# A change to a kernel

A Trainium2 kernel in raw Bass. Each change is traced through the code before it is run; then its result is given, and at the end why.

## The inputs

From the reference program:

~~~python
D_MODEL = 1024
BATCH = 1
SEQ = 512
DEPTH = 1
CHUNK = 64
EPS = 1e-6
SSM_WIDTH = 512
SSM_GROUP = 16
SSM_GROUPS = SSM_WIDTH // SSM_GROUP
SSM_STATE = 64
DT_MIN = 1e-3
DT_MAX = 1e-1
ATT_HEADS = 8
HEAD_DIM = 128
ATT_WIDTH = ATT_HEADS * HEAD_DIM
Q_BLOCK = 128
N_BRANCHES = 2
IN_SPLITS = (
    SSM_WIDTH,
    SSM_WIDTH + ATT_WIDTH,
    SSM_WIDTH + 2 * ATT_WIDTH,
    SSM_WIDTH + 3 * ATT_WIDTH,
    SSM_WIDTH + 3 * ATT_WIDTH + ATT_HEADS,
    SSM_WIDTH + 3 * ATT_WIDTH + ATT_HEADS + D_MODEL,
)
IN_COLS = SSM_WIDTH + 3 * ATT_WIDTH + ATT_HEADS + N_BRANCHES * D_MODEL
PEER_HEADS = 8
PEER_KEYS = 128
PEER_EXPERTS = PEER_KEYS * PEER_KEYS
PEER_QUERY = 256
PEER_HALF = PEER_QUERY // 2
PEER_TOPK = 16
TOKEN_BLOCK = 128
DEPTH_2 = 2
ROPE_THETA = 10000.0
NORM_EPS = 1e-6
A_HEADS = 8
A_NOPE = 64
A_ROPE = 32
A_KV_RANK = 128
A_V_DIM = 64
A_SCALE = (A_NOPE + A_ROPE) ** -0.5
IDX_HEADS = 8
IDX_DIM = 64
TOPK_MAX = 256
B_HEADS = 4
B_QK_DIM = 64
C_HEADS = 16
def setup_inputs(seed=0):
    out = dict(first_inputs(seed))
    for name, value in second_inputs(seed + 1).items():
        if name != "x":
            out[name + "_2"] = value
    return out
def setup_inputs(seed=0):
    import zlib
    import numpy as np
    out = dict(_drawn_inputs(seed))
    spreads = {}
    factors = {'mix_norm_g': 4.815,
     'ssm_a_re': 64.0,
     'ssm_a_im': 3.64,
     'ssm_log_step': 3.778,
     'ssm_b_re': 4.8,
     'ssm_b_im': 4.864,
     'ssm_c_re': 4.852,
     'ssm_c_im': 4.911,
     'q_norm_g': 8.0,
     'k_norm_g': 8.0,
     'ffn_norm_g': 6.378,
     'norm_mix_2': 4.899,
     'norm_ffn_2': 5.333,
     'norm_final_2': 8.112,
     'ev_kv_gain_2': 8.0,
     'ev_lambda_2': 4.304,
     'ev_subln_2': 22.32,
     'od_cmp_pe_2': 12.622}
    for name, (base, spread) in spreads.items():
        noise = np.random.default_rng([zlib.crc32(name.encode()), seed]).standard_normal(out[name].shape)
        drawn = base * np.exp(spread * noise) if base else spread * noise
        out[name] = __import__('jax').numpy.asarray(drawn.astype(out[name].dtype))
    for name, factor in factors.items():
        out[name] = (out[name] * factor).astype(out[name].dtype)
    return out
~~~

## The kernel

This version passes the check below. Parts that the changes do not touch are left out, as marked.

~~~python
import math
from collections import namedtuple
from contextlib import ExitStack, nullcontext
import numpy as np
import concourse.bass as bass
from concourse import mybir
F32 = mybir.dt.float32
BF16 = mybir.dt.bfloat16
F32R = mybir.dt.float32r
U32 = mybir.dt.uint32
ALU = mybir.AluOpType
ACT = mybir.ActivationFunctionType
# ... lines 13 to 24 left out
FOX_H = 8
# ... lines 26 to 28 left out
DIFF_H = 4
# ... lines 30 to 82 left out
def spin(c, bank, n):
    for _ in range(n):
        c.nc.tensor.matmul(c.ps[:, bank, :], c.mask_ident[:, :], c.mask_causal[:, :].unsqueeze(1).to_broadcast([P, TT, P]), start=True, stop=True)
# ... lines 86 to 103 left out
        self.ps = ctx.enter_context(nc.psum_tensor("ps", [P, 8, T], F32))
# ... lines 105 to 129 left out
        self.core, self.used = core, core.used
# ... lines 131 to 139 left out
        self.core.used = self.used
# ... lines 141 to 193 left out
class Feed:
# ... lines 195 to 209 left out
    def act_tile(self, act, i, b):
        c = self.c
        n, column = self.of_tile(i, b)
        x = tile_of(c.xT, i, self.tiles, b)
        act.wait_ge(self.gains_in, 16)
        if self.split:
            c.nc.scalar.activation(rounded(tile_of(c.h.high, i, self.tiles, b)), x, ACT.Identity, scale=c.gains[column]).then_inc(self.high, 1)
        hold(act, self.summed, n + 1, c.act_tick)
        c.nc.scalar.activation(self.squares[:, b % self.ring, :], x, ACT.Square).then_inc(self.squared, 1)
        if not self.split:
            hold(act, self.squared, n + 1, c.act_tick)
            c.nc.scalar.activation(tile_of(self.plain, i, self.tiles, b), x, ACT.Identity, scale=c.gains[column]).then_inc(self.high, 1)
    def dve_tile(self, dve, i, b):
        c = self.c
        n, column = self.of_tile(i, b)
        if self.split:
            dve.wait_ge(self.gains_in, 16)
            dve.wait_ge(self.high, n + 1)
            c.nc.vector.scalar_tensor_tensor(rounded(tile_of(c.h.low, i, self.tiles, b)), tile_of(c.xT, i, self.tiles, b), c.gains[column],
                                             tile_of(c.h.high, i, self.tiles, b), ALU.mult, ALU.subtract).then_inc(self.low, 1)
# ... lines 230 to 329 left out
Programs = namedtuple("Programs", "sync gpsimd tensor scalar vector slots_free tile_free")
def project(c, w, evacuate, rhs=None, ahead=None, whole=None, before={}, after={}, norm=None, between={}, unrolled=(), alternate=False, ctx=None, **more):
    with c.stage() if ctx is None else nullcontext(ctx) as ctx:
        one = projection(c, ctx, w, evacuate, rhs, ahead, whole, before, after, norm, between, unrolled, alternate, **more)
# ... lines 334 to 371 left out
def projection(c, ctx, w, evacuate, rhs=None, ahead=None, whole=None, before={}, after={}, norm=None, between={}, unrolled=(), alternate=False,
               behind=None, wait_x=None, first_bank=0, own_halves=False, behind_tile={}, tail=None, ahead_by_dve=False, followed=False):
# ... lines 374 to 379 left out
    if per_turn > 2 and (behind is None or own_halves):
# ... lines 381 to 397 left out
    def pieces(eng, name, body, last):
        at = 0
        for stop in sorted(between):
            turn_loop(eng, body, at, stop)
            if name in between[stop]:
                between[stop][name](eng)
# ... lines 404 to 447 left out
    def tensor(pe):
        if behind is None:
# ... lines 450 to 455 left out
        def body(i):
            for b in range(per_turn):
                part, bank = b % parts, first_bank + b // parts + (per_turn // parts * (i % 2) if alternate else 0)
# ... lines 459 to 462 left out
                for k in range(w.kt[b]):
# ... lines 464 to 470 left out
                    mm = product(nc, c.ps[:, bank, :], w_high[:, k, :], w_low[:, k, :],
# ... lines 472 to 474 left out
                if isinstance(i, int) and (i, b) in behind_tile:
                    behind_tile[i, b](pe)
# ... lines 477 to 487 left out
        if tail is not None:
            bank, n = tail
            pe.wait_ge(bank_free, freed(turns, 0))
            spin(c, bank, n)
    def scalar(act):
        if behind is not None:
            act.sem_inc(mm_done, per_turn)
        def split(i, b):
            if behind is not None and isinstance(i, int) and i == 0:
                behind.slots_free(act)
# ... lines 498 to 579 left out
    def slots_free(act):
        act.wait_ge(mm_done, freed(turns, per_turn - 1))
    def tile_free(pe, b):
        pe.wait_ge(bank_free, freed(turns, b))
    return Programs(sync, gpsimd, tensor, scalar, vector, slots_free, tile_free)
# ... lines 585 to 591 left out
def tile_of(buf, i, per_turn, b):
    return buf[:, i * per_turn + b, :]
def project_copy(c, w, dest, ahead=None, before={}, after={}, norm=None, between={}, **more):
    nc = c.nc
    def act(eng, i, wait_tile, bank_free, split):
        for b in range(w.per_turn):
            wait_tile(b)
            nc.scalar.activation(tile_of(dest, i, w.per_turn, b), c.ps[:, b, :], ACT.Copy).then_inc(bank_free, 1)
            split(b)
    project(c, w, {"act": act}, ahead=ahead, before=before, after=after, norm=norm, between=between, **more)
def project_scaled(c, w, dest, ahead=None, before={}, behind_tile={}):
# ... lines 603 to 611 left out
    project(c, w, {"act": act, "dve": dve}, ahead=ahead, before=before, behind_tile=behind_tile, tail=(0, 8))
def project_add(c, w, dest, rhs, whole=None, ahead=None, before={}, next_gain=None, plain=None, first=None, ctx=None, ready=None, first_bank=0):
# ... lines 614 to 617 left out
    with c.stage() if ctx is None else nullcontext(ctx) as ctx:
        feed = None if next_gain is None else Feed(c, ctx, next_gain, tiles, plain)
        def dve(eng, i, wait_tile, bank_free):
            for b in range(tiles):
                wait_tile(b)
                d = tile_of(dest, i, tiles, b)
# ... lines 624 to 638 left out
        if first is None or next_gain is not None:
            how["tail"] = (6, 16)
        how.update(rhs=rhs, ahead=ahead, whole=whole, unrolled=unrolled if alternate or first is None else "all", alternate=alternate)
        if first is None:
            project(c, w, ctx=ctx, **how)
        else:
            project_in_turn(c, first, projection(c, ctx, w, behind=first, wait_x=ready, first_bank=first_bank, **how))
def project_swiglu(c, ctx, w, dest, ahead):
# ... lines 647 to 650 left out
    def act(eng, i, wait_tile, bank_free, split):
        for j in range(2):
# ... lines 653 to 656 left out
            high_half(nc, tile_of(dest.high, i, 2, j), gate[:, j, :]).then_inc(dest_high, 1)
            split(2 * j + 1)
    def dve(eng, i, wait_tile, bank_free):
        v = nc.vector
        for j in range(2):
# ... lines 662 to 673 left out
            low_half(v, tile_of(dest.low, i, 2, j), gate[:, j, :], tile_of(dest.high, i, 2, j)).then_inc(dest_low, 1)
# ... lines 675 to 680 left out
    return projection(c, ctx, w, {"act": act, "dve": dve}, ahead=ahead, before={"act": late.root, "dve": invert}, between={1: {}}, behind_tile={(0, 0): late.sum},
                      after={"dve": lambda eng: eng.wait_ge(dest_low, 2 * w.turns + 2)}), ready
def project_rope(c, w, tables, scales, dest, ahead=None, before={}, after={}, beside=None, unturned=None):
    with c.stage() as ctx:
        project_in_turn(c, rotation(c, ctx, w, tables, scales, dest, ahead, before, after, beside, unturned))
def rotation(c, ctx, w, tables, scales, dest, ahead=None, before={}, after={}, beside=None, unturned=None, dims=None, inside={}, **more):
# ... lines 687 to 715 left out
    def dve(eng, i, wait_tile, bank_free):
        for b in range(per_turn):
# ... lines 718 to 730 left out
            if beside is not None:
                beside(eng, i * per_turn + b)
    return projection(c, ctx, w, {"act": act, "pe": pe, "dve": dve}, ahead=ahead, before=before, after=after,
                      unrolled=("all" if unturned is not None else () if beside is None else ("dve",)), **more)
# ... lines 735 to 794 left out
def project_rows(c, w, beside={}, ahead=None, late=None, added=None):
# ... lines 796 to 809 left out
    with nc.Block() as block:
        @block.sync
        def _(sp):
            if "sp" in beside:
                beside["sp"](sp)
# ... lines 815 to 823 left out
            if "sp_last" in beside:
                beside["sp_last"](sp)
# ... lines 826 to 839 left out
        def _(pe):
            if added is not None:
                added.turn(pe)
            for j in range(n_chunks):
                pe.wait_ge(low, j + 1)
                for t in range(TT):
# ... lines 846 to 856 left out
                    if "pe" in beside:
                        beside["pe"](pe, TT * j + t)
        @block.scalar
        def _(act):
# ... lines 861 to 879 left out
            if "act_first" in beside:
                beside["act_first"](act)
            for j in range(n_chunks):
                for t in range(TT):
# ... lines 884 to 891 left out
                    if "act" in beside:
                        beside["act"](act, TT * j + t)
# ... lines 894 to 900 left out
        def _(dve):
# ... lines 902 to 905 left out
            if "dve" in beside:
                beside["dve"](dve)
# ... lines 908 to 923 left out
def store_normed(c, gained, out):
    nc = c.nc
    with c.stage() as ctx:
# ... lines 927 to 930 left out
        bank = lambda t, h: (2 * t + h) % 6
        with nc.Block() as block:
            @block.tensor
            def _(pe):
                late.sum(pe)
                for t in range(TT):
                    for h in range(2):
                        if t == TT - 1:
                            pe.wait_ge(copied[h], 1)
                        for k in range(4):
                            tr = nc.tensor.transpose(c.ps[:, bank(t, h), k * P:(k + 1) * P], gained[:, 4 * h + k, t * P:(t + 1) * P], c.ident[:, :])
                        tr.then_inc(transposed, 1)
            @block.scalar
            def _(act):
                late.root(act)
                late.wait(act)
                for t in range(TT):
                    act.wait_ge(transposed, 2 * t + 1)
                    nc.scalar.activation(rows[:, t, 0:T], c.ps[:, bank(t, 0), :], ACT.Identity, scale=c.rstd_rows[:, t:t + 1]).then_inc(copied[0], 1)
            @block.vector
            def _(dve):
                late.invert(dve)
                late.wait(dve)
                for t in range(TT):
                    dve.wait_ge(transposed, 2 * t + 2)
                    nc.vector.tensor_scalar(rows[:, t, T:D], c.ps[:, bank(t, 1), :], c.rstd_rows[:, t:t + 1], None, ALU.mult).then_inc(copied[1], 1)
# ... lines 957 to 963 left out
def attention(c, turns, units, scale, staging, sinks, lag=3, whole=None):
    nc = c.nc
    steps = [(u, t) for u in range(len(units)) for t in range(TT)]
    n_steps, n_units, n_sinks = len(steps), len(units), len(sinks)
# ... lines 968 to 974 left out
    with c.stage() as ctx:
# ... lines 976 to 997 left out
        with nc.Block() as block:
# ... lines 999 to 1014 left out
            def _(pe):
                def score(i, s):
                    u, t = steps[s]
# ... lines 1018 to 1025 left out
                    w, bank = width[t], s_banks[s % len(s_banks)]
                    out, q = c.ps[:, bank, 0:w], slice(t * P, (t + 1) * P)
# ... lines 1028 to 1039 left out
                    else:
                        mm = nc.tensor.matmul(c.ps[:, bank, w - P:w], c.mask_ident[:, :], c.mask_causal[:, :], start=False, stop=True)
                    mm.then_inc(scored, 1)
                def transposes(i, s):
                    u, t = steps[s]
# ... lines 1045 to 1077 left out
            def move(eng, i, s, sem, copy):
                u, t = steps[s]
# ... lines 1080 to 1085 left out
            def _(act):
# ... lines 1087 to 1094 left out
                def body(i):
                    split(0)
                    split(1)
                    for s in range(n_steps + lag):
                        if 0 < s < n_steps and steps[s][1] == 0:
                            split(steps[s][0] + 1)
                        if s < n_steps:
                            u, t = steps[s]
# ... lines 1103 to 1108 left out
                        if s >= lag:
                            u, t = steps[s - lag]
# ... lines 1111 to 1118 left out
            def _(dve):
                def body(i):
                    def normalise(s):
                        u, t = steps[s]
# ... lines 1123 to 1133 left out
                    for s in range(n_steps + lag):
                        if s < n_steps:
                            u, t = steps[s]
# ... lines 1137 to 1147 left out
                        if s >= lag and steps[s - lag][1] in dve_tiles:
                            move(dve, i, s - lag, pt_dve, nc.vector.tensor_copy)
                loop(dve, body)
def paired_attention(c, pairs, beside=None, spare=None):
    nc = c.nc
    n_pairs = len(pairs)
    steps = [(p, t) for p in range(n_pairs) for t in range(TT)]
    n_steps = len(steps)
# ... lines 1156 to 1164 left out
    moves = [(s, which, engine) for s, (p, t) in enumerate(steps) for which, engine in kinds[t]]
    of_step = lambda s: [g for g, m in enumerate(moves) if m[0] == s]
    up_to = lambda s: sum(len(kinds[t]) for _, t in steps[:s + 1])
    normed_by = lambda engine, s: sum(on_dve(t, a) == (engine == "dve") for _, t in steps[:s + 1] for a in range(2))
    read_before = lambda p: sum(pair["sink"] is not None for pair in pairs[:p])
    with c.stage() as ctx:
# ... lines 1171 to 1176 left out
        def wait_moved(eng, last, engine=None):
# ... lines 1178 to 1181 left out
        def move(eng, g, sem, copy):
            s, which, _ = moves[g]
            p, t = steps[s]
# ... lines 1185 to 1190 left out
        with nc.Block() as block:
            @block.tensor
            def _(pe):
                def score(s):
                    p, t = steps[s]
# ... lines 1196 to 1209 left out
                def turn(s):
                    p, t = steps[s]
# ... lines 1212 to 1237 left out
                for s in range(n_steps + lag):
                    if s < n_steps:
                        score(s)
                    if s >= lag:
                        p, t = steps[s - lag]
# ... lines 1243 to 1248 left out
            def _(act):
# ... lines 1250 to 1253 left out
                for s in range(n_steps + lag):
                    if s < n_steps:
                        p, t = steps[s]
# ... lines 1257 to 1262 left out
                    if s >= lag:
                        p, t = steps[s - lag]
# ... lines 1265 to 1272 left out
            def _(pool):
                for s, (p, t) in enumerate(steps):
# ... lines 1275 to 1280 left out
            def _(dve):
                v = nc.vector
                def normalise(s):
                    p, t = steps[s]
# ... lines 1285 to 1299 left out
                def mix(s):
                    p, t = steps[s]
# ... lines 1302 to 1306 left out
                for s in range(n_steps + lag):
                    if s < n_steps:
                        p, t = steps[s]
# ... lines 1310 to 1320 left out
                    if beside is not None and s < n_steps:
                        beside(dve, s)
# ... lines 1323 to 1400 left out
def fox_attention(c, w_rows, f_bias, q_gain, k_gain, qkT, ahead, load_y):
    nc = c.nc
    with c.stage() as ctx:
# ... lines 1404 to 1424 left out
        head_norm_beside_rows(c, w_rows, qkT, gains, ahead, load_gains, spread_gains, forget, load_y)
        def head(s):
            return dict(q=qkT[:, s, :], k=lambda i: qkT[:, s + FOX_H, :], v=lambda j: v[:, j, s * P:(s + 1) * P], mask=None, slots=[],
                        ones=rounded(c.ones[0:2, :]), bias=lambda i: rounded(cum_rows[:, s, :]), out=c.ps[:, 7, :], sum=c.ps[:, 7, :], first=True, last=True)
        attention(c, 1, [head(s) for s in range(FOX_H)], 1.0, {}, {s: (lambda i, s=s: qkT[:, s, :]) for s in range(FOX_H)},
                  whole=lambda u: qkT[:, u::FOX_H, :])
# ... lines 1431 to 1485 left out
        self.S = [ctx.sbuf(n, [P, PAIRS, SPANS]) for n in ("s_re", "s_im")]
# ... lines 1487 to 1494 left out
def ssm(c, A, w_u, w_qk, ahead, qkT, ygT, y_dram):
    with c.stage() as ctx:
        tables = SsmTables(ctx, ygT)
        entry(c, A, tables, w_u, w_qk, qkT)
        scan(c, tables, w_qk, ahead, qkT, ygT, y_dram)
# ... lines 1500 to 1557 left out
def entry(c, A, tb, w_u, w_qk, room):
    nc = c.nc
    with c.stage() as ctx:
# ... lines 1561 to 1572 left out
        given, steps = spare[:, 0:3 * P].rearrange("j (x n) -> j x n", n=P), spare[:, 3 * P:3 * P + 2]
# ... lines 1574 to 1576 left out
        def load_first(sp):
# ... lines 1578 to 1581 left out
            sp.dma_start(steps[:, :], A["ssm_log_step"][0].rearrange("(j two) -> j two", two=2)).then_inc(param_in, 16)
# ... lines 1583 to 1617 left out
        def parameters(dve):
# ... lines 1619 to 1626 left out
            v.tensor_copy(given[:, 2, :].rearrange("j (two s) -> j two s", two=2), steps[:, :].unsqueeze(2).to_broadcast([PAIRS, 2, SSM_S])).then_inc(expanded, 1)
# ... lines 1628 to 1718 left out
        def move(act, groups):
            for n in groups:
                act.wait_ge(turned, n + 1)
                bank = c.ps[:, 4 + n % 4, :]
                if n < KD:
                    nc.scalar.activation(c.xT[:, n, :], bank, ACT.Copy).then_inc(moved, 1)
                else:
                    x = n - KD
                    view = bank.rearrange("p (t q two h) -> p two t q h", t=SSM_T, two=2, h=SSM_H)
# ... lines 1728 to 1753 left out
def scan(c, tb, w_qk, ahead, qkT, ygT, y_dram):
    nc = c.nc
    with c.stage() as ctx:
# ... lines 1757 to 1887 left out
        project_copy(c, w_qk, qkT, ahead, ctx=ctx, ahead_by_dve=True, tail=(6, 12), before={"sp": load_u, "dve": sweeps}, after={"sp": lambda sp: sp.wait_ge(y_saved, 16 * 4)},
                     between={1: {"pe": fill, "act": move}, 4: {"act": band}, 6: {"pe": outputs, "act": gelus}})
def merge(c, A, ygT, yg_in, attT, weights, ahead):
    nc = c.nc
    w_merge, w_out = weights
    with c.stage() as ctx:
# ... lines 1894 to 1911 left out
        def act(eng, i, wait_tile, bank_free, split):
# ... lines 1913 to 1920 left out
            high_half(nc, tile_of(mixed_halves.high, i, 1, 0), mixed[:, :]).then_inc(mixed_high, 1)
        def dve(eng, i, wait_tile, bank_free):
            eng.wait_ge(bank_free, i * 4 + (4 + 2))
            nc.vector.tensor_tensor(part[:, 0, :], sig[:, 1, :], tile_of(attT, i, 1, 0), ALU.mult).then_inc(parted, 1)
# ... lines 1925 to 1932 left out
            low_half(nc.vector, tile_of(mixed_halves.low, i, 1, 0), mixed[:, :], tile_of(mixed_halves.high, i, 1, 0)).then_inc(mixed_low, 1)
# ... lines 1934 to 1951 left out
def first_mix(c, A, ahead):
# ... lines 1953 to 1957 left out
    with c.stage() as ctx:
        ygT = ctx.sbuf("ygT", [P, SSM_T, T])
        qkT = ctx.sbuf("qkT", [P, 2 * FOX_H, T])
        yg_in = ctx.sem("yg_in")
        y_dram = c.nc.dram_tensor("y_phases", (P, SSM_G, SPANS), F32).ap()
        ssm(c, A, w_u, w_qk, w_rows, qkT, ygT, y_dram)
# ... lines 1964 to 1968 left out
        fox_attention(c, w_rows, A["fox_forget_bias"][0], A["q_norm_g"][0], A["k_norm_g"][0], qkT, w_merge, load_y)
        merge(c, A, ygT, yg_in, qkT, (w_merge, w_out), ahead)
# ... lines 1971 to 2109 left out
def peer_scores(c, w_query, gain, sub_keys, route, room, ahead):
    nc = c.nc
    per_turn = w_query.per_turn
    with c.stage() as ctx:
# ... lines 2114 to 2139 left out
        def score(pe, i, b, bank_free):
            pe.wait_ge(copied, i * per_turn + (b + 1))
            pe.sem_inc(bank_free, 1)
            for t in range(TT):
                mm = nc.tensor.matmul(c.ps[:, 4 + b, t * P:(t + 1) * P], query[:, b, t * P:(t + 1) * P], tile_of(keysT, i, per_turn, b), start=True, stop=True)
# ... lines 2145 to 2186 left out
class Route:
# ... lines 2188 to 2202 left out
        self.both = ctx.sbuf("both", [P, 3, SLOTS], U32)
# ... lines 2204 to 2240 left out
    def experts(self, step, dve, t, between=None):
# ... lines 2242 to 2256 left out
        if between is not None:
            between(0)
# ... lines 2259 to 2269 left out
        if between is not None:
            between(1)
# ... lines 2272 to 2525 left out
def peer_experts(c, uT, uv, route, h_row, ring, room, opening, next_gain, ahead):
# ... lines 2527 to 2544 left out
    with c.stage() as ctx:
# ... lines 2546 to 2570 left out
        with nc.Block() as block:
# ... lines 2572 to 2624 left out
            def _(pe):
# ... lines 2626 to 2639 left out
                for bank in range(2 * DENSE):
                    mm = nc.tensor.matmul(c.ps[:, bank, :], c.mask_ident[:, :], c.mask_causal[:, 0:1].to_broadcast([P, T]), start=True, stop=True)
# ... lines 2642 to 2801 left out
EV = dict(nope=0, rope=512, ckv=768, krope=896, iq=928, ik=1440, iw=1504, qb=1512, kb=2024, vb=2536)
def even_weights(A):
# ... lines 2804 to 2808 left out
    def shared(i, b):
# ... lines 2810 to 2813 left out
    return dict(rows=rows, qk=columns(w_in, 2, 4, EV["qb"]), shared=Weights(2, 4, shared), nope=columns(w_in, 1, 4, EV["nope"]),
                out=columns(A["ev_w_out"][0], 2, 4))
def even_mix(c, A, w, ahead, oT):
    nc = c.nc
    w_in = A["ev_w_in"][0]
    with c.stage() as ctx:
# ... lines 2820 to 2827 left out
        with c.stage() as choosing:
# ... lines 2829 to 2837 left out
            with c.stage() as scoring:
                w["rows"].buffers = [ckv, iw, vb]
                with c.stage() as norming:
                    added = AddRows(c, norming, by_rows(oT), [score[:, t, :] for t in range(TT)] + [knT[:, t, :] for t in range(TT)])
                    project_rows(c, w["rows"], {"sp": lambda sp: (rope.load(sp), lam.load(sp), up.load(sp)), "pe": added.widen, "dve": lambda dve: rope.scale(dve, added)}, w["shared"],
                                 added, added)
                iqT = oT[:, 0:DSA_H // 2, :]
                qkT = scoring.sbuf("qkT", [P, 2 * DIFF_H, T])
# ... lines 2846 to 2853 left out
                shared = rotation(c, rotating, w["shared"], lambda i, b: angles[4 * i + b], lambda i, b: scales[4 * i + b], lambda i, b: dests[4 * i + b], w["qk"],
                                  latents_before, unturned=len(dests), dims=[64 if of is tables[64] else 32 for of in angles], inside=inside, followed=True)
                indexed = index_scores(c, rotating, iqT, ikT, iw, score, best, left, up, oT[:, 4:8, :], shared)
                search = differential(c, w, tables[64], vb, oT, lam, score, best, left, add_mask, qkT, rotating, shared, indexed)
            qnT = oT[:, 0:DSA_H // 2, :]
            with c.stage() as norming:
# ... lines 2860 to 2863 left out
                project_scaled(c, w["nope"], qnT, w["out"], before=subln, behind_tile=sums)
        def pair(j):
            half = lambda b: slice(64 * b, 64 * b + 64)
            rows = lambda b: slice(32 * (2 * (j % 2) + b), 32 * (2 * (j % 2) + b) + 32)
            return dict(scores=lambda b: [(qnT[half(b), j, :], knT[half(b), j, :]), (qrT[rows(b), j // 2, :], krope[rows(b), :])],
                        mask=lambda t: add_mask[:, t, 0:P * (t + 1)], v=lambda b, x: values[:, x, (2 * j + b) * 64:(2 * j + b) * 64 + 64], gate=None,
                        out=lambda b: c.ps[half(b), 7, :], first=True, last=True, sink=oT[:, j, :])
        paired_attention(c, [pair(j) for j in range(DSA_H // 2)])
        o_halves = c.halves(ctx, "o", [P, KD, T])
        project_add(c, w["out"], c.xT, o_halves, oT, ahead, next_gain=A["norm_ffn"][0])
class Lambda:
    def __init__(self, c, ctx, given):
        self.c, self.given = c, given
        self.lam, self.both, self.dots = (ctx.sbuf(n, shape) for n, shape in (("lam", [P, 4, 64]), ("both", [P, 2, 64]), ("dots", [P, 2])))
        self.minus, self.of_turn = ctx.sbuf("minus", [P, 1]), ctx.sbuf("of_turn", [P, 2])
        self.lam_in, self.dotted, self.exped = ctx.sem("lam_in"), ctx.sem("dotted"), ctx.sem("exped")
    def load(self, sp):
        sp.dma_start(self.lam[:, :, :], self.given.partition_broadcast(P)).then_inc(self.lam_in, 16)
    def dve(self, dve):
        v = self.c.nc.vector
        step = Chain(dve, self.c.dve_step)
        step.mark(v.memset(self.of_turn[:, 0:1], 64 ** -0.5))
        step.mark(v.memset(self.of_turn[:, 1:2], 1.0))
        dve.wait_ge(self.lam_in, 16)
        step(v.tensor_tensor(self.both[:, :, :], self.lam[:, 0::2, :], self.lam[:, 1::2, :], ALU.mult))
        v.tensor_reduce(self.dots[:, :], self.both[:, :, :], AX.X, ALU.add).then_inc(self.dotted, 1)
        dve.wait_ge(self.exped, 1)
        step(v.scalar_tensor_tensor(self.minus[:, :], self.dots[:, 1:2], -LAM_INIT, self.dots[:, 0:1], ALU.add, ALU.subtract))
    def act(self, act):
        act.wait_ge(self.dotted, 1)
        self.c.nc.scalar.activation(self.dots[:, :], self.dots[:, :], ACT.Exp).then_inc(self.exped, 1)
class KeysAndValues:
    def __init__(self, c, ctx, w_uk, w_uv, keysT, knT, values):
        self.c, self.given, self.keysT, self.knT, self.values = c, (w_uk, w_uv), keysT, knT, values
        self.w_uk, self.w_ukT = (values[:, t, :].rearrange("p (j n) -> p j n", n=P) for t in range(2))
        self.w_uv = values[:, TT - 1, :].rearrange("p (h d) -> p h d", d=64)
        self.up_in, self.turned, self.moved, self.made, self.copied = (ctx.sem(n) for n in ("up_in", "up_turned", "up_moved", "made", "copied"))
        self.banks = (5, 6, 7, 4)
    def load(self, sp):
        sp.dma_start(self.w_uk[:, :, :], self.given[0].rearrange("(j two) d c -> (two d) j c", two=2)).then_inc(self.up_in, 16)
        sp.dma_start(self.w_uv[:, :, :], self.given[1].rearrange("h c d -> c h d")).then_inc(self.up_in, 16)
    def pe(self, pe, part):
        c, mm = self.c, self.c.nc.tensor.matmul
        if part == 0:
            pe.wait_ge(self.up_in, 32)
            for j in range(4):
                tr = c.nc.tensor.transpose(c.ps[:, 4, j * P:(j + 1) * P], self.w_uk[:, j, :], c.ident[:, :])
            tr.then_inc(self.turned, 1)
        elif part == 1:
            pe.wait_ge(self.moved, 1)
            for j in range(4):
                for two in range(2):
                    r = slice(64 * two, 64 * two + 64)
                    made = mm(c.ps[r, self.banks[j], :], self.w_ukT[:, j, r], self.keysT[:, :], start=True, stop=True)
                made.then_inc(self.made, 1)
        else:
            for t in range(TT):
                pe.wait_ge(self.copied, t + 1)
                mm(c.ps[:, self.banks[t], :], self.keysT[:, t * P:(t + 1) * P], self.w_uv[:, :, :].rearrange("p h d -> p (h d)"), start=True, stop=True).then_inc(self.made, 1)
    def act(self, act, part):
        c, copy = self.c, self.c.nc.scalar.activation
        if part == 0:
            act.wait_ge(self.turned, 1)
            copy(self.w_ukT[:, :, :], c.ps[:, 4, :].rearrange("p (j c) -> p j c", j=4), ACT.Copy).then_inc(self.moved, 1)
        elif part == 1:
            for j in range(4):
                act.wait_ge(self.made, j + 1)
                copy(self.knT[:, j, :], c.ps[:, self.banks[j], :], ACT.Copy, scale=A_SCALE).then_inc(self.copied, 1)
        else:
            for t in range(TT):
                act.wait_ge(self.made, 4 + t + 1)
                copy(self.values[:, t, :], c.ps[:, self.banks[t], :], ACT.Copy).then_inc(self.copied, 1)
            act.wait_ge(self.copied, 4 + TT)
def differential(c, w, rope64, vb, oT, lam, score, best, left, add_mask, qkT, rotating, shared, indexed):
    rounds = DSA_SEL // 8
    tiles = range(2, TT)
    beside_tiles = 2 * DIFF_H - 2
    def lead(dve):
        take_best(c, Chain(dve, c.dve_step), score, best, left, tiles, 0)
    def beside_queries(dve, n):
# ... lines 2944 to 2950 stand in the diff
    def beside(dve, s):
        if 1 <= s <= len(rest):
            take_best(c, Chain(dve, c.dve_step), score, best, left, rest[s - 1][1], rest[s - 1][0])
    def head(s):
        half = lambda m: slice(64 * m, 64 * m + 64)
        return dict(scores=lambda m: [(qkT[half(m), s, :], qkT[half(m), s + DIFF_H, :])], mask=None, v=lambda m, j: vb[:, j, s * P:(s + 1) * P],
                    mix=lam.minus[:, 0:1], out=lambda m: c.ps[:, 7, :], first=True, last=True, sink=oT[:, s + 4, :])
    paired_attention(c, [head(s) for s in range(DIFF_H)], beside=beside, spare=oT[:, 0:2, :])
    late = range(beside_tiles + 3, rounds)
    def search(dve, at, to):
        for n in late[at:to]:
            take_best(c, Chain(dve, c.dve_step), score, best, left, tiles, n)
        if to is None:
            choose_keys(c, dve, score, best, left, add_mask)
    return search
def latents(c, ctx, gain, ckv, keysT):
    nc = c.nc
    gains = ctx.sbuf("gains", [P, P])
    squares = ctx.sbuf("squares", [P, TT, P])
    rstd = ctx.sbuf("rstd", [P, TT])
    gain_in, squared, averaged, inverted, rooted, normed, turned, copied = (
        ctx.sem(n) for n in ("gain_in", "squared", "averaged", "inverted", "rooted", "normed", "turned", "copied"))
    def sp_part(sp):
        sp.dma_start(gains[:, :], gain.partition_broadcast(P)).then_inc(gain_in, 16)
    def act_first(act):
        for t in range(TT):
            nc.scalar.activation(squares[:, t, :], ckv[:, t, :], ACT.Square, accum_out=rstd[:, t:t + 1]).then_inc(squared, 1)
    def act_part(act):
        act.wait_ge(inverted, 1)
        nc.scalar.activation(rstd[:, :], rstd[:, :], ACT.Sqrt).then_inc(rooted, 1)
    def dve_part(dve):
        dve.wait_ge(squared, TT)
        nc.vector.tensor_scalar(rstd[:, :], rstd[:, :], 1.0 / P, EPS, ALU.mult, ALU.add).then_inc(averaged, 1)
        dve.wait_ge(averaged, 1)
        nc.vector.reciprocal(rstd[:, :], rstd[:, :]).then_inc(inverted, 1)
        dve.wait_ge(rooted, 1)
        dve.wait_ge(gain_in, 16)
        for t in range(TT):
            nc.vector.scalar_tensor_tensor(ckv[:, t, :], ckv[:, t, :], rstd[:, t:t + 1], gains[:, :], ALU.mult, ALU.mult).then_inc(normed, 1)
    def turn(pe, tiles_free):
        pe.wait_ge(normed, TT)
        tiles_free(3)
        for t in range(TT):
            tr = nc.tensor.transpose(c.ps[:, 6, t * P:(t + 1) * P], ckv[:, t, :], c.ident[:, :])
        tr.then_inc(turned, 1)
    def copy(act):
        act.wait_ge(turned, 1)
        nc.scalar.activation(keysT[:, :], c.ps[:, 6, :], ACT.Copy).then_inc(copied, 1)
        act.wait_ge(copied, 1)
    return {"sp": sp_part, "act_first": act_first, "act": act_part, "dve": dve_part}, {("pe", 1, 0): turn, ("act", 1, 0): copy}
def index_scores(c, ctx, iqT, ikT, iw, score, best, left, up, relus, shared):
    assert DSA_SEL // 8 == 2 * DSA_H
    nc = c.nc
    IH = DSA_H
    width = [P * (t + 1) for t in range(TT)]
    weights = ctx.sbuf("weights", [P, TT, IH])
    made, rectified, summed = ctx.sem("made"), ctx.sem("rectified"), ctx.sem("summed")
    steps = [(t, h) for t in range(1, TT) for h in range(IH)]
    def tensor(pe):
        for n, (t, h) in enumerate(steps):
            if n < 4:
                shared.tile_free(pe, n)
            else:
                pe.wait_ge(rectified, n - 3)
            r = slice(64 * (h % 2), 64 * (h % 2) + 64)
            nc.tensor.matmul(c.ps[:, n % 4, 0:width[t]], iqT[r, h // 2, t * P:(t + 1) * P], ikT[r, 0:width[t]],
# ... lines 3017 to 3023 stand in the diff
                up.act(act, t - 1)
            act.wait_ge(made, n + 1)
            if n >= 4:
                act.wait_ge(summed, n - 3)
            nc.scalar.activation(relus[:, n % 4, 0:width[t]], c.ps[:, n % 4, 0:width[t]], ACT.Relu, scale=64 ** -0.5).then_inc(rectified, 1)
    def vector(dve):
        v = nc.vector
        step = Chain(dve, c.dve_step)
        step(v.tensor_scalar(weights[:, :, :], iw[:, :, :], float(IH) ** -0.5, None, ALU.mult))
        for n, (t, h) in enumerate(steps):
            dve.wait_ge(rectified, n + 1)
            s, factor = score[:, t, 0:width[t]], weights[:, t, h:h + 1]
            if h == 0:
                v.tensor_scalar(s, relus[:, n % 4, 0:width[t]], factor, None, ALU.mult).then_inc(summed, 1)
            else:
                dve.wait_ge(summed, n)
                v.scalar_tensor_tensor(s, relus[:, n % 4, 0:width[t]], factor, s, ALU.mult, ALU.add).then_inc(summed, 1)
            if h == IH - 1:
                dve.wait_ge(summed, n + 1)
                last = score[:, t, t * P:(t + 1) * P]
                step(v.tensor_tensor(last, last, c.causal[:, :], ALU.add))
            if t >= 2:
# ... lines 3046 to 3052 stand in the diff
    for t, eight, after, before in of:
        step.mark(v.max(eight, before))
    step.wait()
    for t, eight, after, before in of:
        step.mark(v.match_replace(after, eight, before, LOWEST))
    step.wait()
def choose_keys(c, dve, score, best, left, add_mask):
    v = c.nc.vector
    step = Chain(dve, c.dve_step)
    for t in range(1, TT):
        step.mark(v.tensor_tensor(left[t], left[t], score[:, t, 0:P * (t + 1)], ALU.is_equal))
    step.wait()
    for t in range(1, TT):
        step.mark(v.tensor_scalar(add_mask[:, t, 0:P * (t + 1)], left[t], NEG, None, ALU.mult))
    step.mark(v.tensor_copy(add_mask[:, 0, 0:P], c.mask_causal[:, :]))
    step.wait()
OD = dict(q=0, kc=1024, vc=1280, ks=1536, vs=1792, kw=2048, vw=2304, gates=2560)
GW = NSA_G * NSA_D
def odd_weights(A):
    w_in, w_out = A["od_w_in"][0], A["od_w_out"][0]
    view = w_in.rearrange("(k p) n -> p k n", p=P)
    KEYS = [OD[name] + b * P for name in ("kc", "ks", "kw", "vc") for b in range(2)]
    def tile(i, j):
        if i < 2:
            return [((slice(None), slice(None), slice(64 * b, 64 * b + 64)),
                     view[:, :, i * 512 + (b * 256 + j * 64):i * 512 + (b * 256 + j * 64) + 64]) for b in range(2)]
        col = KEYS[(i - 2) * 4 + j]
        return [((slice(None), slice(x * KD // 2, (x + 1) * KD // 2), slice(None)), view[:, x * KD // 2:(x + 1) * KD // 2, col:col + P]) for x in range(2)]
    def out_tile(i, m):
        return [((slice(64 * b, 64 * b + 64), slice(4 * g, 4 * g + 4), slice(None)),
                 w_out[g * 512 + b * 256:g * 512 + b * 256 + 256, :].rearrange("(j d) n -> d j n", d=64)[:, :, bass.ds(i * 512 + m * P, P)])
                for b in range(2) for g in range(2)]
    rows = RowWeights(w_in, [(OD["vs"], GW, "vs", ACT.Copy), (OD["vw"], GW, "vw", ACT.Copy), (OD["gates"], 3 * NSA_H, "gates", ACT.Sigmoid)])
    return dict(rows=rows, qkv=Weights(4, 4, tile), out=Weights(2, 4, out_tile, can_split=0))
def odd_mix(c, A, w, ahead):
    nc = c.nc
    w_in = A["od_w_in"][0]
    with c.stage() as ctx:
        oT = ctx.sbuf("oT", [P, KD, T])
        with c.stage() as mixing:
            qT = mixing.sbuf("qT", [P, KD, T])
            kT = mixing.sbuf("kT", [P, 6, T])
            vs, vw = (mixing.sbuf(n, [P, TT, GW]) for n in ("vs", "vw"))
            gates = mixing.sbuf("gates", [P, TT, 3 * NSA_H])
            order = mixing.sbuf("order", [P, TT, 3, NSA_H])
            pcT = mixing.sbuf("pcT", [P, 4, T])
            vcr = mixing.sbuf("vcr", [P, 2, NSA_D])
            def projections(load, vcT, after):
                with c.stage() as inner:
                    w["rows"].buffers = dict(vs=vs, vw=vw, gates=gates)
                    rope = RopeTables(c, inner, (64,))
                    with c.stage() as norming:
                        late = Late(c, norming, rows=True)
                        project_rows(c, w["rows"], {"sp": rope.load, "dve": lambda dve: rope.scale(dve, late)}, w["qkv"], late)
                    dests = [qT[:, n, :] for n in range(KD)] + [kT[:, n, :] for n in range(6)] + [vcT[:, n, :] for n in range(2)]
                    project_rope(c, w["qkv"], [rope.of[64]] * 4, lambda i, b: NSA_D ** -0.5 if i < 2 else 1.0, lambda i, b: dests[4 * i + b], w["out"],
                                 {"sp": load, "dve": lambda dve: reorder_gates(c, dve, gates, order)}, after, unturned=len(dests) - 2)
            compressed(c, A, w, qT, kT, order, pcT, vcr, oT[:, 0:5, :], projections)
            nsa_attention(c, qT, kT, vs, vw, order, pcT, vcr, oT)
        o_halves = c.halves(ctx, "o", [P, KD, T])
        project_add(c, w["out"], c.xT, o_halves, oT, ahead, next_gain=A["norm_ffn"][1])
def reorder_gates(c, dve, gates, order):
    step = Chain(dve, c.dve_step)
    for t in range(TT):
        for kind in range(3):
            for i in range(2):
                step.mark(c.nc.vector.tensor_copy(order[:, t, kind, 8 * i:8 * i + 8].rearrange("p (j b) -> p j b", b=2),
                                                  gates[:, t, 24 * i + kind:24 * i + 24:3].rearrange("p (b j) -> p j b", b=2)))
    step.wait()
def compressed(c, A, w, qT, kT, order, pcT, vcr, key_tokens, projections):
    nc = c.nc
    NP = CMP_N + 1
    PAIRS_L = CMP_LEN // 2
    KEYS_MADE = 10
    with c.stage() as ctx:
        w1 = ctx.sbuf("w1", [P, 2, PAIRS_L, P])
        w2 = ctx.sbuf("w2", [P, 2, NSA_D])
        pe_rows = ctx.sbuf("pe_rows", [PAIRS_L, 2, P])
        masks = ctx.sbuf("masks", [P, 2, TT, NP])
        cmp_in, keys_padded = ctx.sem("cmp_in"), ctx.sem("keys_padded")
# ... lines 3133 to 3165 left out
        scored, topped, less, exped, shared, weighed, turned, copied = (
            ctx.sem(n) for n in ("scored", "topped", "less", "exped", "shared", "weighed", "turned", "copied"))
        made_bank, score_bank, turn_bank = (4, 6), (2, 3, 5, 7), (4, 6, 0, 2)
        full = [P, NSA_H, NP]
        with nc.Block() as block:
# ... lines 3171 to 3174 left out
            def _(pool):
# ... lines 3176 to 3182 left out
                def weigh(t):
                    pool.wait_ge(shared, t + 1)
# ... lines 3185 to 3259 left out
            def _(dve):
# ... lines 3261 to 3268 left out
                def share_of(t):
# ... lines 3270 to 3278 left out
                    v.tensor_tensor(den, den, order[:, t, 0, :], ALU.mult).then_inc(shared, 1)
# ... lines 3280 to 3363 left out
~~~

## The check

Each version is built for the chip and then run in the instruction-level simulator with its race detector on. The run must end, and the outputs must be finite and agree with the reference within bounds. A version can fail by a data race, a semaphore race, a deadlock, NaN or inf, wrong values, a read of memory that it has not written, or a refusal by the build. The simulator fills memory that was never written with NaN and refuses most reads of bytes that still belong to an earlier tile.

## Change 1, to the kernel above

~~~diff
--- before.py
+++ after.py
@@ -2944,7 +2944,8 @@
         if n < beside_tiles:
             take_best(c, Chain(dve, c.dve_step), score, best, left, tiles, n + 1)
     queries = rotation(c, rotating, w["qk"], [rope64] * 4, lambda i, b: lam.of_turn[:, i:i + 1] if isinstance(i, int) else lam.of_turn[:, bass.ds(i, 1)],
-                       lambda i, b: tile_of(qkT, i, 4, b), w["nope"], {"dve": lead}, beside=beside_queries, behind=indexed, tail=(0, 16))
+                       lambda i, b: tile_of(qkT, i, 4, b), w["nope"], {"dve": lead}, beside=beside_queries, behind=indexed, tail=(0, 16),
+                       behind_tile={(0, b - 1): lambda pe, b=b: indexed.tile_free(pe, b) for b in range(1, 4)})
     project_in_turn(c, shared, indexed, queries)
     rotating.__exit__()
     rest = [(n, tiles) for n in range(beside_tiles + 1, beside_tiles + 3)]
@@ -3017,7 +3018,9 @@
                              start=True, stop=True).then_inc(made, 1)
             if h == IH // 2:
                 up.pe(pe, t - 1)
-        pe.wait_ge(rectified, len(steps))
+        bank_rectified(pe, 0)
+    def bank_rectified(pe, bank):
+        pe.wait_ge(rectified, len(steps) - 3 + bank)
     def scalar(act):
         for n, (t, h) in enumerate(steps):
             if n >= 1 and steps[n - 1][1] == IH // 2 + 1:
@@ -3046,7 +3049,7 @@
                 take_best(c, step, score, best, left, [1], n - IH)
     def nothing(eng):
         pass
-    return Programs(nothing, nothing, tensor, scalar, vector, shared.slots_free, None)
+    return Programs(nothing, nothing, tensor, scalar, vector, shared.slots_free, bank_rectified)
 def take_best(c, step, score, best, left, tiles, n):
     v = c.nc.vector
     of = [(t, best[:, t, :], left[t], left[t] if n else score[:, t, 0:P * (t + 1)]) for t in tiles]
~~~

### Trace

1. The hunks in order.
   - Hunk 1: the `queries` rotation gains `behind_tile` with keys (0,0), (0,1), (0,2), which call `indexed.tile_free(pe, 1)`, `(pe, 2)`, `(pe, 3)`. It touches PE order and PSUM banks 1 to 3.
   - Hunk 2: the closing PE wait of `index_scores` falls from `len(steps)` to `bank_rectified(pe, 0)`, on semaphore `rectified`.
   - Hunk 3: the last `Programs` field becomes `bank_rectified` instead of `None`.

2. Numbers. `steps` runs t = 1..3 with 8 heads, so 24 steps, n = 0..23, on bank `n % 4`. The last users are n=20 (bank 0), 21 (bank 1), 22 (bank 2) and 23 (bank 3). The relu of step n brings `rectified` to n+1. The new target is `len(steps) - 3 + bank`: 21, 22, 23, 24. Each value is exactly the last reader's increment. Only the ScalarE activation increments `rectified`, and that queue is strict FIFO, so 21 cannot be met by a later relu.

3. Which banks do the query tiles write? The projection body sets `bank = first_bank + b // parts + ...`, and `queries` passes neither `first_bank` nor `alternate`. `parts` is in left-out lines; `index_scores` pairs `shared.tile_free(pe, n)` with bank n, and `project_copy` reads `c.ps[:, b, :]` for tile b, which fits one bank per tile.

4. First trip by hand. PE waits for 21 and writes tile 0 into bank 0, whose relu n=20 is done. Then `behind_tile[0, 0]` waits for 22 and tile 1 goes to bank 1. Waits for 23 and 24 precede tiles 2 and 3. The printed hook stands after the product call of tile b, before the loop reaches b+1. Meanwhile ScalarE may read bank 1 for n=21 while PE writes bank 0: different banks, which the Trainium skill says do not collide.

5. Does the hook fire? It needs `isinstance(i, int)`. `queries` has `unrolled=("dve",)` and no `between`, so PE's form of i depends on `turn_loop` and left-out lines of `projection`. A register i would drop the three waits for banks 1 to 3. Evidence for an integer: `split` calls `behind.slots_free(act)` only under `isinstance(i, int) and i == 0`, and `indexed` carries `shared.slots_free` for this very use. Evidence against: `lam.of_turn` has a `bass.ds(i, 1)` branch. The printed lines lean to an integer first turn when `behind` is given, without settling it for PE.

6. The old wait for 24 also covered more than banks 0 to 3. `up.pe(pe, 2)` at n=20 writes banks 5, 6, 7, 4; `up.act(act, 2)` runs on ScalarE before the relu of n=22. Could the rotation's PE part write banks 4 to 7 before that copy has read them? Query tile 0 must first leave PSUM, because TensorE cannot read PSUM. The rotation has an `act` part, and ScalarE issues the query program after all of `indexed`, including `up.act` part 2. If that part makes the copy that the PE part waits for, FIFO closes it; the body is left out. The plain products touch only banks 0 to 3.

7. Deadlock? PE waiting for 22, 23 or 24 has already issued all 24 index matmuls and the `up` matmuls of part 2. ScalarE then needs only `made`, `summed` and the `up` semaphores; VectorE's `vector` needs only `rectified` and its own chain. Nothing there waits for a query tile, so the queue drains.

8. Semaphore race on `mm_done`? `act.sem_inc(mm_done, per_turn)` adds 4 at the start of the query program, and query products may now add earlier. Only three tiles can complete before `rectified` reaches 24, so their sum alone stays below 4. ScalarE's own waits follow its increment. Waits on other engines with targets of 1 to 3 would matter, and are not printed.

9. Names and arguments. `rotation` forwards `**more`, and `projection` accepts `behind_tile`; the printed return passes no second one. `b=b` binds each key's bank. `bank_rectified` is defined before any engine program runs. If a hidden line uses `behind.tile_free` when it is not `None`, the extra wait has the right target.

10. Weighing: the riskiest new access is query tile 1 into bank 1 while relu n=21 may be unread; `pe.wait_ge(rectified, len(steps) - 3 + bank)` closes it provided the first turn is an integer. A data race from a register turn is the remaining possibility. The forecast is a pass.

Verdict before the run: it passes the check (chance of passing: 77 in 100).

### Result

The version failed with a data race.

~~~text
PsumBankConflict: PSUM bank conflict (core 0): PE WRITE(ps) and the earlier Activation READ(ps) both use PSUM bank 1, partitions 0-31, and nothing orders them: the earlier instruction is Activation instruction #1215 and engine PE is only synchronized with Activation instructions through #1214.
Prior Instruction I-13050 : ACT Activation wait:S[summed_402]>=18 out=[dt.float32@room_203_set+2560:[[4096, 128], [1, 512]]] in=[dt.float32@ps_set+512:[[4096, 128], [1, 512]], 0, 0.125, 0] func=ActivationFunctionType.Relu  update:S[rectified_401]++1
Current Instruction I-12811 :  PE Matmult wait:S[bank_free_407]>=R[PE_tmp_12807] out=[dt.float32@ps_set+512:[[4096, 128], [1, 512]]] in=[dt.float32r@h_low_7_set:[[4096, 128], [1, 512]], dt.float32r@w_high_15_set+1024:[[2048, 128], [1, 128]]] start_tensor_calc=True stop_tensor_calc=False tile_size=(128, 128) tile_position=(0, 0) 
~~~

## Trying a fix

Step 5 found this fault. Activation #1215, waiting for `summed` at 18, is relu n=21 reading bank 1; PE, synchronized through #1214, only has relu n=20. The matmul I-12811 waits through register R[PE_tmp_12807]: the turn is likely a register, so the `behind_tile` waits were dropped.

~~~diff
--- before.py
+++ after.py
@@ -732,5 +732,5 @@
                 beside(eng, i * per_turn + b)
     return projection(c, ctx, w, {"act": act, "pe": pe, "dve": dve}, ahead=ahead, before=before, after=after,
-                      unrolled=("all" if unturned is not None else () if beside is None else ("dve",)), **more)
+                      unrolled=("all" if unturned is not None or "behind_tile" in more else () if beside is None else ("dve",)), **more)
 ROWS_N = 256
 class RowWeights:
~~~

With `"all"` the PE turn should be an integer, so the three hooks emit waits for `rectified` at 22, 23 and 24 before banks 1 to 3 are written. `project_add` already combines `"all"` with `behind`. The new risks are hidden branches of the rotation that see an integer turn with `unturned` absent, and an access to banks 4 to 7 that the first message hid. Neither seems likely, so a pass is expected. Chance of passing: 80 in 100.

The patched version passed the check.

The pass bears out that the queries' PE turn was not an integer, and that `"all"` makes it one; the version was not run on a chip. The patch cures the fault: the three waits now stand before banks 1 to 3. It gives up the looped turns of `queries` on PE. What PE's hidden loop does with `"all"` was inferred from other callers, and that part was a guess.

## Why change 1 failed

`behind_tile` is honoured only under `if isinstance(i, int) and (i, b) in behind_tile`, and before the repair `rotation` unrolled only VectorE when `beside` was given and `unturned` was not. PE's turn was a register, so it issued none of the three waits and, when it wrote bank 1, was ordered only behind the relu of n=20.

Before the change, the closing `pe.wait_ge(rectified, len(steps))` covered the last relu of all four banks, whatever form the turn took.

The fault is also real on a chip. By the Trainium skill's page "PSUM — Partial Sum Buffer", a TensorE write and a ScalarE access to one bank and quadrant at once raise `PSUM_COLLISION`, and readers mostly get wrong data.

The trace in hindsight. Step 5 asked the right question, "Does the hook fire?", and named the dropped waits, then judged that the printed lines "lean to an integer first turn". The evidence it used, the guarded `behind.slots_free(act)`, only shows that the body can meet an integer; it does not make PE's i one.

A printed contrast was missed: `project_swiglu` passes `between={1: {}}` together with `behind_tile={(0, 0): late.sum}`, an empty cut whose likely use is to split off turn 0. With `unrolled` naming only `"dve"` and a `bass.ds(i, 1)` branch in the call itself, a register on PE was the better reading.

Step 4's waits for 22 to 24 therefore never happened in the failing version. Steps 2 and 3 hold. The doubts of steps 6 and 8 are not reported in the patched version, which keeps the same early release.

To carry over. When a full wait is replaced by hooks keyed on an integer turn, check that the engine issuing them really unrolls that turn; compare other callers of the same hook for the argument that unrolls the turns or cuts the first one off.
